# A change to a kernel

A Trainium2 kernel in raw Bass. Each change is traced through the code before it is run; then its result is given, and at the end why.

## The inputs

From the reference program:

~~~python
D_MODEL = 1024
BATCH = 1
SEQ = 256
DEPTH = 2
HEAD_DIM = 64
A_HEADS = 8
A_KV = 2
B_HEADS = 8
B_KV = 2
C_HEADS = 16
D_FF = 2816
GRID_W = 64
Q_BLOCK = 128
WINDOW = 128
NA_KH = 8
NA_KW = 16
ROPE_THETA = 10000.0
EPS = 1e-6
EVEN_IN = (A_HEADS + 2 * A_KV + B_HEADS + 2 * B_KV) * HEAD_DIM
EVEN_OUT = (A_HEADS + B_HEADS) * HEAD_DIM
ODD_IN = 3 * C_HEADS * HEAD_DIM
ODD_OUT = C_HEADS * HEAD_DIM
NEG_INF = -1e30
DEPTH_2 = 1
N_META = 16
BLK = 128
META_BLK = BLK
MLA_HEADS = 6
MLA_Q_RANK = 256
MLA_KV_RANK = 128
MLA_NOPE = 64
MLA_ROPE = 32
MLA_V = 64
DIFF_HEADS = 4
DIFF_QK = 32
DIFF_V = 2 * DIFF_QK
SWA_HEADS = 6
SWA_KV_HEADS = 2
SWA_HD = 64
REL_BUCKETS = 32
REL_MAX_DIST = 128
N_BIAS_HEADS = DIFF_HEADS + SWA_HEADS
D_FF_2 = -(-(8 * D_MODEL) // (3 * 256)) * 256
NEG_INF_2 = -1e30
D_IN = sum(IN_WIDTHS)
IN_OFFSETS = tuple(sum(IN_WIDTHS[:i + 1]) for i in range(len(IN_WIDTHS) - 1))
D_MIX = MLA_HEADS * MLA_V + DIFF_HEADS * DIFF_V + SWA_HEADS * SWA_HD
def setup_inputs(seed=0):
    out = dict(first_inputs(seed))
    for name, value in second_inputs(seed + 1).items():
        if name != "x":
            out[name + "_2"] = value
    return out
def setup_inputs(seed=0):
    import zlib
    import numpy as np
    out = dict(_drawn_inputs(seed))
    spreads = {}
    factors = {'a_q_norm': 5.744,
     'a_k_norm': 6.304,
     'b_sink': 8.0,
     'c_rel_bias': 2.761,
     'attn_norm_2': 3.943,
     'mla_q_norm_2': 8.0,
     'mla_kv_norm_2': 8.0,
     'diff_lambda_2': 64.0,
     'diff_subln_2': 39.177,
     'swa_sinks_2': 43.236,
     'ffn_norm_2': 4.041,
     'final_norm_2': 8.119}
    for name, (base, spread) in spreads.items():
        noise = np.random.default_rng([zlib.crc32(name.encode()), seed]).standard_normal(out[name].shape)
        drawn = base * np.exp(spread * noise) if base else spread * noise
        out[name] = __import__('jax').numpy.asarray(drawn.astype(out[name].dtype))
    for name, factor in factors.items():
        out[name] = (out[name] * factor).astype(out[name].dtype)
    return out
~~~

## The kernel

This version passes the check below. Parts that the changes do not touch are left out, as marked.

~~~python
import math
from contextlib import ExitStack
import numpy as np
import concourse.bass as bass
from concourse import mybir
F32 = mybir.dt.float32
F32R = mybir.dt.float32r
ACT = mybir.ActivationFunctionType
ALU = mybir.AluOpType
AX = mybir.AxisListType
P = 128
D = 1024
SEQ = 256
TT = SEQ // P
KT = D // P
FF = 2816
FT = FF // P
RING = 6
BLK = 1024
# ... lines 20 to 22 left out
GRID_W = 64
ROWS = SEQ // GRID_W
KH, KW = 8, 16
META = 16
KEYS2 = SEQ + META
KEY_AT = (0, P + META)
META_AT = P
SEEN = (P + META, KEYS2)
# ... lines 31 to 33 left out
N_BIAS = 10
REACH = KEYS2 - 1
NB_DIST = REACH + SEQ + 1
# ... lines 37 to 54 left out
M_DK, M_DV, M_SK, M_SV, M_CKV, M_KR, M_KRR, M_TMP1, M_TMP2, M_V, M_SQ, M_ROT = (
    0, 256, 512, 640, 768, 896, 928, 1056, 1088, 1120, 1504, 1632)
MWORK = 2144
MROWS = 64
# ... lines 59 to 108 left out
def constants():
    parts = constant_parts()
# ... lines 111 to 160 left out
N_PB = 4
ALL_UNITS = EVEN_U + ODD_U + SECOND_U
SECOND_PAIRS = [SECOND_U[i:i + 2] for i in range(0, len(SECOND_U), 2)]
# ... lines 164 to 198 left out
def build(nc, a, out):
    ctx = ExitStack()
    with ctx:
        def sb(name, shape, dt=F32):
            return ctx.enter_context(nc.sbuf_tensor("sb_" + name, shape, dt))
        def sem(name):
            return ctx.enter_context(nc.semaphore(name))
        w_raw = sb("w_raw", [P, RING, BLK])
        w_hi = sb("w_hi", [P, RING, BLK], F32R)
# ... lines 208 to 237 left out
        dist_dram = nc.dram_tensor("dist_dram", [N_BIAS, 2, NB_DIST], F32, kind="Internal").ap()
        near_dram = nc.dram_tensor("near_dram", [16, GRID_W, 2 * ROWS - 1, GRID_W], F32, kind="Internal").ap()
        far_dram = nc.dram_tensor("far_dram", [N_BIAS, SEQ, KEYS2], F32, kind="Internal").ap()
        gu = ctx.enter_context(nc.psum_tensor("gu", [P, 2, 2, 512], F32))
# ... lines 242 to 304 left out
        k_gain, sub_gain = head_gain[:, 0:HD], head_gain[:, HD:2 * HD]
        loaded = [sem(f"loaded{i}") for i in range(RING)]
        gain_rows_loaded, gain_turned, gain_ready = sem("gain_rows_loaded"), sem("gain_turned"), sem("gain_ready")
# ... lines 308 to 314 stand in the diff
        row_squares = sem("row_squares")
        sums_added, sums_made, mean_ready = sem("sums_added"), sem("sums_made"), sem("mean_ready")
        last_squares, last_gained, low_ready, high_ready, low_stored = (
            sem("last_squares"), sem("last_gained"), sem("low_ready"), sem("high_ready"), sem("low_stored"))
        rows_made, rows_copied, x_scaled = sem("rows_made"), sem("rows_copied"), sem("x_scaled")
        k_turned, k_copied, chunk_ready = sem("k_turned"), sem("k_copied"), sem("chunk_ready")
        latent_scaled, rot_copied, diff_scaled, diff_turned = sem("latent_scaled"), sem("rot_copied"), sem("diff_scaled"), sem("diff_turned")
        rot_half, w_qb_loaded = sem("rot_half"), sem("w_qb_loaded")
        meta_squares, meta_rstd, meta_xn_ready, meta_turned = sem("meta_squares"), sem("meta_rstd"), sem("meta_xn_ready"), sem("meta_turned")
        meta_hi, meta_split, out_squares, out_rstd = sem("meta_hi"), sem("meta_split"), sem("out_squares"), sem("out_rstd")
        half_copied, gu_summed, tanh_done, gated_ready = sem("half_copied"), sem("gu_summed"), sem("tanh_done"), sem("gated_ready")
        hidden_ready, hidden_hi, hidden_split = sem("hidden_ready"), sem("hidden_hi"), sem("hidden_split")
        y_first, dve_step, y_bank = sem("y_first"), sem("dve_step"), sem("y_bank")
        proj_ready, head_sums, head_rstd, prep_done = sem("proj_ready"), sem("head_sums"), sem("head_rstd"), sem("prep_done")
        meta_ready, job_done, job_copied = sem("meta_ready"), sem("job_done"), sem("job_copied")
        meta_exchanged = sem("meta_exchanged")
        scores_ready, max_ready, exp_ready = sem("scores_ready"), sem("max_ready"), sem("exp_ready")
        probs_ready, probs_turned, probs_t_ready = sem("probs_ready"), sem("probs_turned"), sem("probs_t_ready")
        pv_done, out_hi, out_split = sem("pv_done"), sem("out_hi"), sem("out_split")
        last_gain_loaded = sem("last_gain_loaded")
        q_table_loaded, even_row_made, even_row_copied = sem("q_table_loaded"), sem("even_row_made"), sem("even_row_copied")
        raw_copied, swapped, q_half, q_ready = sem("raw_copied"), sem("swapped"), sem("q_half"), sem("q_ready")
        keys_squared = sem("keys_squared")
        qk_ready, odd_row_made, odd_row_copied = sem("qk_ready"), sem("odd_row_made"), sem("odd_row_copied")
        near_gathered, near_loaded, near_masked, near_stored = sem("near_gathered"), sem("near_loaded"), sem("near_masked"), sem("near_stored")
        lam_sums, lam_exp, dist_done, dist_ready = sem("lam_sums"), sem("lam_exp"), sem("dist_done"), sem("dist_ready")
        tables_ready, diff_hi, diff_split = sem("tables_ready"), sem("diff_hi"), sem("diff_split")
        row_made, row_copied, scaled = sem("row_made"), sem("row_copied"), sem("scaled")
        expanded, ident_loaded = sem("expanded"), sem("ident_loaded")
        diff_copied, latent_made = sem("diff_copied"), sem("latent_made")
        latent_copied, latent_loaded = sem("latent_copied"), sem("latent_loaded")
# ... lines 346 to 361 left out
        MIX = {
# ... lines 363 to 384 left out
        def _(sp):
# ... lines 386 to 390 left out
            def ffn_loads(n0, gate, up, down):
# ... lines 392 to 397 left out
                def rows(n, slot, f):
                    src = down[bass.ds(f * P, P), :].rearrange("p (k c) -> p k c", k=1)
# ... lines 400 to 402 left out
                first = 0
                if n0 == 0:
# ... lines 405 to 408 left out
                    first = 1
# ... lines 410 to 420 left out
            for step in PLAN:
                if step[0] == "ffn":
                    ffn_loads(FIRST[step[1]], *FFN_W[step[2]])
                if step[0] == "mix":
                    w_in, groups, w_out, _, _ = MIX[step[2]]
# ... lines 426 to 435 left out
                    if step[2] == "second":
# ... lines 437 to 448 left out
                        for h0, h1 in SWA_PAIRS:
                            if h1 - h0 == 1:
                                load(n, n % RING, w_in_v[:, :, IN2_SQ + HD * h0:IN2_SQ + HD * h0 + P], (KT, P))
                            else:
                                sp.wait_ge(lo_done, n - RING + 1)
                                dst = w_raw[:, n % RING, :].rearrange("p (k c) -> p k c", k=KT)
                                for i, h in enumerate((h0, h1)):
                                    c0 = IN2_SQ + HD * h
                                    sp.dma_start(dst[:, :, HD * i:HD * i + HD], w_in_v[:, :, c0:c0 + HD]).then_inc(loaded[n % RING], 16)
# ... lines 458 to 477 left out
        def _(pool):
# ... lines 479 to 483 left out
            def sum_inner_squares():
                acc = sq_acc[:, 1, :]
                pool.wait_ge(inner_squares, 2)
                chain(nc.gpsimd.tensor_tensor(acc, inner_sq[:, 0, :], inner_sq[:, 1, :], ALU.add))
                pool.wait_ge(inner_squares, 3)
                chain(nc.gpsimd.tensor_tensor(acc, acc, inner_sq[:, 2, :], ALU.add))
                pool.wait_ge(inner_squares, 4)
                chain(nc.gpsimd.tensor_tensor(acc, acc, inner_sq[:, 3, :], ALU.add))
                nc.gpsimd.tensor_tensor(acc[:, 0:SEQ], acc[:, 0:SEQ], acc[:, SEQ:2 * SEQ], ALU.add).then_inc(inner_added, 1)
            def power(dst, src, rows=P):
                return nc.gpsimd.tensor_tensor(dst, src, minus_half[0:rows, :].broadcast_to([rows, src.shape[1]]), ALU.pow)
# ... lines 495 to 500 stand in the diff
                    return
                if j == 7:
                    sum_inner_squares()
                pool.wait_ge(mean_ready, i)
                if j == 7:
# ... lines 506 to 510 left out
                    chain(nc.gpsimd.tensor_scalar(m7, m7, 1.0, EPS, ALU.mult, ALU.add))
# ... lines 512 to 515 left out
            def rows_rstd(done, count, rows, c, sem_out):
                pool.wait_ge(done, count)
                chain(nc.gpsimd.tensor_scalar(mean_sq[0:rows, c:c + 1], sq_sum[0:rows, c:c + 1], 1.0 / D, EPS, ALU.mult, ALU.add))
# ... lines 519 to 524 left out
            def scale_latents():
# ... lines 526 to 536 left out
                nc.gpsimd.tensor_scalar(v, v, hrstd[0:MROWS, 4:5], None, ALU.mult).then_inc(latent_scaled, 1)
# ... lines 538 to 562 left out
            def axial_keys():
# ... lines 564 to 567 left out
                parts = lambda z: z.rearrange("p (h a c) -> p h a c", h=2, a=2)
# ... lines 569 to 595 left out
            def expand_biases():
# ... lines 597 to 599 left out
                for at, key, n in ((KEY_AT[0], 0, P), (KEY_AT[1], P, P), (META_AT, -META, META)):
                    table_at = 0 if at == META_AT else NB_DIST
                    src = bass.AP(dist_dram.tensor, table_at + REACH + key, [[2 * NB_DIST, N_BIAS], [-1, SEQ], [1, n]])
                    pool.dma_start(far_dram[:, :, at:at + n], src).then_inc(expanded, 16)
            def near_table():
                pool.wait_ge(x_updated, 4 * INDEX[2] + 4)
                n_rows = 2 * ROWS - 1
                for r in range(n_rows):
                    src = bass.AP(a["c_rel_bias"].tensor, (KH - ROWS + r) * 31 + KW - 1, [[15 * 31, 16], [-1, GRID_W], [1, GRID_W]])
# ... lines 609 to 661 left out
            def load_biases(b0, n):
                pool.wait_ge(expanded, 16 * 3)
                pool.wait_ge(near_stored, 64)
                for b in range(b0, b0 + n):
                    if b >= N_BT:
                        pool.wait_ge(max_ready, LAST_OF_BIAS[b - N_BT] + 1)
                    for i in range(2):
                        if b < 16:
                            dst = bias_t[GRID_W * i:GRID_W * (i + 1), b % N_BT, :, 0:SEQ]
                            src = bass.AP(near_dram.tensor, (b * GRID_W * (2 * ROWS - 1) + ROWS - 1 - i) * GRID_W,
                                          [[(2 * ROWS - 1) * GRID_W, GRID_W], [-2 * GRID_W, TT], [1, SEQ]])
                        else:
                            dst = bias_t[:, b % N_BT, i, 0:SEEN[i]]
                            head = b - 16 if b < 16 + DIFF_H else DIFF_H + SWA_ORDER[b - 16 - DIFF_H]
                            src = far_dram[head, i * P:(i + 1) * P, 0:SEEN[i]]
# ... lines 677 to 719 left out
            chain(nc.gpsimd.tensor_scalar(mean_sq[:, c + 1:c + 2], last_means[:, 0:1], last_means[:, 1:2], EPS, ALU.add, ALU.add))
            power(rstd[:, c + 1:c + 2], mean_sq[:, c + 1:c + 2]).then_inc(out_rstd, 1)
        @block.scalar
        def _(act):
            def split_hi(n, slot, loads, w=BLK, first=False):
                act.wait_ge(loaded[slot], 16 * loads)
                if not first:
                    act.wait_ge(block_used, n - RING + 1)
                nc.scalar.activation(w_hi[:, slot, 0:w], w_raw[:, slot, 0:w], ACT.Copy).then_inc(hi_done, 1)
            def split_any(n):
                if n < BLOCKS:
                    split_hi(n, n % RING, loads_of(n), WIDTH_OF[n], n < RING)
            def norm(j):
                i, g = INDEX[j], GAIN_COL[j]
                if j == 0:
# ... lines 735 to 753 stand in the diff
                    act.wait_ge(gain_ready, 3)
                for b in range(4):
                    act.wait_ge(x_updated, 4 * i + b + 1)
                    for k in (2 * b, 2 * b + 1):
                        nc.scalar.activation(act_t[:, k, 0:SEQ], x[:, k, :], ACT.Copy, scale=gain_t[:, g + k:g + k + 1]).then_inc(h_hi, 1)
# ... lines 759 to 769 left out
            def meta_to_hi():
                act.wait_ge(meta_turned, 1)
                src = y[:, 2, 0:KT * META].rearrange("p (k c) -> p k c", k=KT)
                for d in range(2):
                    ins = nc.scalar.activation(meta_v[:, :, d, d, :], src, ACT.Copy)
                ins.then_inc(meta_hi, 1)
            def final_norm():
# ... lines 777 to 782 left out
                act.wait_ge(block_used, BLOCKS)
# ... lines 784 to 786 left out
                nc.scalar.activation(xn[:, 1, 0:512], xn[:, 1, 0:512], ACT.Copy, scale=rstd[:, c + 1:c + 2]).then_inc(low_ready, 1)
                act.wait_ge(low_ready, 1)
                act.dma_start(out[0, P:2 * P, 0:512], xn[:, 1, 0:512]).then_inc(low_stored, 16)
            def copy_half(n, b, w):
                act.wait_ge(block_used, n + 1)
                nc.scalar.activation(halves[:, b, w, :], gu[:, b, w, SEQ:2 * SEQ], ACT.Copy).then_inc(half_copied, 1)
# ... lines 793 to 795 left out
            def hidden_to_hi(tile, n_free, b, h=None):
                act.wait_ge(hidden_ready, tile + 1)
                if n_free is not None:
                    act.wait_ge(block_used, n_free + 1)
                nc.scalar.activation(hid_t[:, b if h is None else h, 0, :], hidden[:, b, :], ACT.Copy).then_inc(hidden_hi, 1)
# ... lines 801 to 820 left out
                        def split(c):
                            split_hi(base + c, (n0 + 3 * b + c) % RING, i + loads_of(n0 + 3 * b + c))
# ... lines 823 to 864 left out
            def copy_probs(un):
                act.wait_ge(probs_turned, un.t + 1)
                if un.u >= SECOND_U[0].u:
                    first = un if un.diff or un.t % 2 == 0 else ALL_UNITS[un.u - 1]
# ... lines 869 to 927 left out
            def exchange(c0, w, src):
                nc.scalar.activation(mwork[32:MROWS, c0:c0 + w], src[0:32, :], ACT.Copy)
                return nc.scalar.activation(mwork[0:32, c0:c0 + w], src[32:MROWS, :], ACT.Copy)
            def second_mix(n0):
                t0 = RSTD_COL[7]
                over_rms = [rstd[:, t0 + t:t0 + t + 1] for t in range(TT)]
                used = MIX["second"][4]
                def split(m):
                    split_any(n0 + AHEAD + m)
                for m in range(4):
                    split(m)
                act.wait_ge(block_used, n0 + 4)
                exchange(M_DK, 512, y[:, 1, :]).then_inc(meta_exchanged, 1)
                act.wait_ge(rstd_ready, INDEX[7] + 1)
                for t in range(TT):
                    ins = nc.scalar.activation(wcol(t, S_DK, 512), gu[:, 0, t, :], ACT.Copy, scale=over_rms[t])
                ins.then_inc(proj_ready, 1)
                split(4)
                act.wait_ge(rows_made, 1)
                nc.scalar.activation(row7, y[:, 0, 0:SEQ], ACT.Copy)
                nc.scalar.activation(row6, y[:, 0, SEQ:2 * SEQ], ACT.Copy).then_inc(rows_copied, 1)
                split(5)
                for c in range(2):
                    act.wait_ge(k_turned, c + 1)
                    nc.scalar.activation(kt[:, c, :], y[:, 2 + c, 0:KEYS2], ACT.Copy).then_inc(k_copied, 1)
# ... lines 953 to 956 left out
                for j, pair in enumerate(SECOND_PAIRS):
                    if j:
                        for un in SECOND_PAIRS[j - 1]:
                            if un.t is not None:
# ... lines 961 to 970 stand in the diff
                        act.wait_ge(block_used, n0 + 12)
                        exchange(M_SK, 256, gu[:, 0, 1, 0:256]).then_inc(meta_exchanged, 1)
                        for t in range(TT):
                            ins = nc.scalar.activation(wcol(t, S_SK, 256), gu[:, 1, 1, t * SEQ:(t + 1) * SEQ], ACT.Copy, scale=over_rms[t])
                        ins.then_inc(proj_ready, 1)
                    if j == 3:
                        act.wait_ge(k_turned, 3)
                        nc.scalar.activation(kt[:, 2, :], gu[:, 1, 1, 0:KEYS2], ACT.Copy).then_inc(k_copied, 1)
                    if j < 4:
                        split(8 + 2 * j)
                    for step in {4: (0, 1, 2), 5: (7, 8), 6: (10, 11, 12)}.get(j, ()):
# ... lines 982 to 988 left out
                    if j == 6:
                        for i in range(2):
                            act.wait_ge(diff_turned, i + 1)
                            nc.scalar.activation(out_pair("second", 3 + i)[:, 0:SEQ], y[:, diff_bank(i), 0:SEQ], ACT.Copy).then_inc(diff_hi, 1)
# ... lines 993 to 995 left out
                    if j == 1:
                        act.wait_ge(proj_ready, used + 2)
                        for c0, w, s0, to in ((S_CQ, 256, 0, q_latent), (S_CKV, P, 2, kv_latent)):
# ... lines 999 to 1005 stand in the diff
                        split(9 + 2 * j)
                    for step in {4: (3, 5), 5: (9,)}.get(j, ()):
                        latent_copy(step)
# ... lines 1009 to 1012 left out
            def even_mix(n0):
                t0 = RSTD_COL[1]
                over_rms = [rstd[:, t0 + t:t0 + t + 1] for t in range(TT)]
                split_any(n0 + AHEAD)
                meta_to_hi()
                split_any(n0 + AHEAD + 1)
                act.wait_ge(rstd_ready, INDEX[1] + 1)
                act.wait_ge(block_used, n0 + 2)
                for t in range(TT):
                    ins = nc.scalar.activation(wcol(t, 2 * P, 2 * P), gu[:, 1, 0, t * SEQ:(t + 1) * SEQ], ACT.Copy, scale=over_rms[t])
                ins.then_inc(proj_ready, 1)
                act.wait_ge(even_row_made, 1)
                nc.scalar.activation(row6, y[:, 0, 0:SEQ], ACT.Copy).then_inc(even_row_copied, 1)
                split_any(n0 + AHEAD + 2)
# ... lines 1027 to 1029 left out
                act.wait_ge(block_used, n0 + 4)
                for t in range(TT):
                    ins = nc.scalar.activation(wcol(t, 0, 2 * P), gu[:, 0, 0, t * SEQ:(t + 1) * SEQ], ACT.Copy, scale=over_rms[t])
                ins.then_inc(proj_ready, 1)
                def raw(c):
                    act.wait_ge(block_used, n0 + 4 + c + 1)
# ... lines 1036 to 1041 left out
                def split(c):
                    split_any(n0 + AHEAD + 4 + c)
                def keys(i):
# ... lines 1045 to 1047 left out
                    nc.scalar.activation(kt[:, at:at + 2, 0:SEQ], gu[:, 1, 1, :].rearrange("p (a c) -> p a c", a=2), ACT.Copy).then_inc(job_copied, 1)
                keys(0)
                raw(0)
                act.wait_ge(proj_ready, 2)
# ... lines 1052 to 1076 left out
            def mix(kind, n0):
# ... lines 1078 to 1083 left out
                _, groups, _, units, g0 = MIX[kind]
# ... lines 1085 to 1127 left out
        def _(dve):
# ... lines 1129 to 1133 left out
            def split_lo(n, slot, w=BLK):
                dve.wait_ge(hi_done, n + 1)
                nc.vector.tensor_tensor(w_lo[:, slot, 0:w], w_raw[:, slot, 0:w], w_hi[:, slot, 0:w].bitcast(F32),
                                        ALU.subtract).then_inc(lo_done, 1)
            def split_any(n):
                if n < BLOCKS:
                    split_lo(n, n % RING, WIDTH_OF[n])
            def gain_columns():
                dve.wait_ge(gain_turned, 1)
                nc.vector.tensor_copy(gain_t[:, 0:2 * KT], gu[:, 1, 1, 0:2 * KT]).then_inc(gain_ready, 1)
            def other_gains():
                dve.wait_ge(gain_turned, 2)
                nc.vector.tensor_copy(gain_t[:, 2 * KT:9 * KT], y[:, 3, 2 * KT:9 * KT]).then_inc(gain_ready, 1)
                dve.wait_ge(gain_ready, 2)
                g6, g7 = KT * GAIN_AT[6], KT * GAIN_AT[7]
                nc.vector.tensor_tensor(gain_t[:, 9 * KT:10 * KT], gain_t[:, g6:g6 + KT], gain_t[:, g7:g7 + KT], ALU.mult).then_inc(gain_ready, 1)
            def to_x(version, b, scale):
# ... lines 1151 to 1153 left out
                else:
                    if b < 3:
                        dve.wait_ge(y_bank, 3 * (version - 1) + b + 1)
                    else:
                        dve.wait_ge(block_used, BLOCKS_BEFORE[version])
                    src = mixed({2: "even", 5: "odd", 7: "second"}.get(version, "ffn"), b)
                    if version == 7 and b == 0:
                        dve.wait_ge(x_scaled, 2)
                    ins = nc.vector.scalar_tensor_tensor(out=x_bank(b), in0=src, scalar=scale, in1=x_bank(b), op0=ALU.mult, op1=ALU.add)
                ins.then_inc(x_updated, 1)
            def to_lo(j, b):
                i, g = INDEX[j], GAIN_COL[j]
                for k in (2 * b, 2 * b + 1):
                    dve.wait_ge(h_hi, 8 * i + k + 1)
# ... lines 1168 to 1186 stand in the diff
                to_lo(j, 0)
                to_x(i, 2, scale)
                to_lo(j, 1)
# ... lines 1190 to 1192 left out
            def add_squares(j):
                i, acc = INDEX[j], sq_acc[:, 0, :]
                dve.wait_ge(squares, 4 * i - 2)
                chain(nc.vector.tensor_tensor(acc, x_sq[:, 0, :], x_sq[:, 1, :], ALU.add))
                dve.wait_ge(squares, 4 * i - 1)
                chain(nc.vector.tensor_tensor(acc, acc, x_sq[:, 2, :], ALU.add))
                dve.wait_ge(squares, 4 * i)
                chain(nc.vector.tensor_tensor(acc, acc, x_sq[:, 3, :], ALU.add))
                nc.vector.tensor_tensor(acc[:, 0:SEQ], acc[:, 0:SEQ], acc[:, SEQ:2 * SEQ], ALU.add).then_inc(sums_added, 1)
            def mean_of(j):
                dve.wait_ge(sums_made, INDEX[j])
                c = RSTD_COL[j]
                if j == 7:
                    c6 = RSTD_COL[INNER]
                    nc.vector.tensor_scalar(mean_sq[:, c6:c6 + TT], y[:, 0, 0:TT], 1.0 / D, EPS, ALU.mult, ALU.add)
# ... lines 1208 to 1223 left out
            def meta_to_lo():
                dve.wait_ge(meta_hi, 1)
                src = y[:, 2, 0:KT * META].rearrange("p (k c) -> p k c", k=KT)
# ... lines 1227 to 1329 left out
                def split(i):
                    split_any(n0 + AHEAD + i)
# ... lines 1332 to 1393 left out
            def chunk_out(c, n0):
                dve.wait_ge(block_used, n0 + CHUNK_BLOCK[c] + 1)
                nc.vector.scalar_tensor_tensor(out=qt[:, c, :], in0=gu[:, CHUNK_BANK[c], 1, 0:SEQ], scalar=(DQK if c < 2 else HD) ** -0.5,
                                               in1=row7, op0=ALU.mult, op1=ALU.mult).then_inc(chunk_ready, 1)
            def turn_rot(i):
# ... lines 1399 to 1404 left out
                nc.vector.tensor_tensor(qt[0:rows, 8 + i, :], tmp[:, 0:SEQ], tmp[:, SEQ:], ALU.add).then_inc(rot_copied, 1)
            def copy_second_probs(j):
                first, un = SECOND_PAIRS[j]
# ... lines 1408 to 1410 left out
                dve.wait_ge(pv_done, first.t)
                nc.vector.tensor_copy(prob_t[:, un.t % 2, 0:2 * SEQ], y[:, turn_bank(un), :]).then_inc(probs_t_ready, 1)
            def second_mix(n0):
# ... lines 1414 to 1429 stand in the diff
                dve.wait_ge(rows_copied, 1)
                chunk_out(0, n0)
                split(4)
# ... lines 1433 to 1484 left out
            def scores(un):
# ... lines 1486 to 1492 left out
                src = gu[:, un.u % 2, 0, :]
# ... lines 1494 to 1606 left out
            def mix(kind, n0):
                _, groups, _, units, _ = MIX[kind]
# ... lines 1609 to 1629 left out
            for step in PLAN:
                if step[0] in ("ffn", "mix"):
                    next_n = FIRST[step[1] + (2 if step[0] == "mix" else 1)] + AHEAD if step[1] < 10 else BLOCKS
                if step[0] == "norm":
# ... lines 1634 to 1637 left out
                    if j == 0:
                        for n in range(2, AHEAD - 1):
                            split_lo(n, n)
                        for b in range(4):
                            to_x(0, b, scale)
                        split_lo(AHEAD - 1, AHEAD - 1)
                    else:
                        split_any(next_n - 2)
                    if j > 0 and j in MEANS_AT_ONCE:
                        mean_of(j)
                    if j > 0:
                        split_any(next_n - 1)
# ... lines 1650 to 1652 left out
                if step[0] == "mix":
                    mix(step[2], FIRST[step[1]])
                    scale = 1.0
# ... lines 1656 to 1664 stand in the diff
                pe.wait_ge(gain_rows_loaded, 16)
                nc.tensor.transpose(gu[:, 1, 1, 0:2 * KT], gain_rows[0:2 * KT, :], ident[0:2 * KT, 0:2 * KT]).then_inc(gain_turned, 1)
                pe.wait_ge(x_loaded, 16 * TT)
# ... lines 1668 to 1677 left out
            def column_sums(j):
                pe.wait_ge(sums_added, INDEX[j])
                if j == 7:
                    pe.wait_ge(inner_added, 1)
                for s in range(2 if j == 7 else 1):
                    for t in range(TT):
                        ins = nc.tensor.matmul(y[:, 0, s * TT + t:s * TT + t + 1], sq_acc[:, s, t * P:(t + 1) * P],
                                               ones[:, 0:1], start=True, stop=True)
                ins.then_inc(sums_made, 1)
            def first_tile(n, j):
                i = INDEX[j]
                for k in range(KT):
                    pe.wait_ge(h_split, 8 * i + k + 1)
                    for w in range(2):
                        s = (n + w) % RING
                        if k == 0:
                            pe.wait_ge(lo_done, n + w + 1)
                        cols = slice(k * P, (k + 1) * P)
                        parts = [(w_hi, 2 * SEQ), (w_lo, SEQ)]
                        if k == KT - 1:
                            parts.reverse()
                        for q, (part, width) in enumerate(parts):
                            ins = nc.tensor.matmul(gu[:, 0, w, 0:width], part[:, s, cols], act_t[:, k, 0:width],
                                                   start=(k == 0 and q == 0), stop=(k == KT - 1 and q == 1))
                        if k == KT - 1:
# ... lines 1703 to 1709 stand in the diff
                def low(w, ks):
                    pe.wait_ge(lo_done, w + 1)
                    for k in ks:
                        ins = nc.tensor.matmul(gu[:, 0, w, 0:SEQ], w_lo[:, w, k * P:(k + 1) * P], act_t[:, k, 0:SEQ], start=False, stop=(k == KT - 1))
# ... lines 1714 to 1726 stand in the diff
                    pe.wait_ge(lo_done, n + w + 1)
                    if not isinstance(tile, int) or tile >= 2:
                        pe.wait_ge(gu_summed, tile * 2 + (w - 3))
                    for k in range(KT):
# ... lines 1731 to 1733 left out
                        parts = [(w_hi, 2 * SEQ), (w_lo, SEQ)]
                        if k == KT - 1:
                            parts.reverse()
                        for i, (part, width) in enumerate(parts):
                            ins = nc.tensor.matmul(gu[:, b, w, 0:width], part[:, s, cols], act_t[:, k, 0:width],
                                                   start=(k == 0 and i == 0), stop=(k == KT - 1 and i == 1))
                    ins.then_inc(block_used, 1)
            def cols_block(n, slot, rhs_hi, rhs_lo, first):
                s = slot % RING
                pe.wait_ge(lo_done, n + 1)
                for b in range(4):
                    for c in range(2):
                        cols = slice((2 * b + c) * P, (2 * b + c + 1) * P)
                        for i, (part, rhs) in enumerate(((w_hi, rhs_hi), (w_hi, rhs_lo), (w_lo, rhs_hi))):
                            ins = nc.tensor.matmul(y[:, b, c * SEQ:(c + 1) * SEQ], part[:, s, cols], rhs,
                                                   start=(first and c == 0 and i == 0), stop=False, skip_group_check=True)
                ins.then_inc(block_used, 1)
# ... lines 1751 to 1757 left out
            def half_block(n, kind, at, banks):
# ... lines 1759 to 1761 left out
                pe.wait_ge(lo_done, n + at + 1)
# ... lines 1763 to 1768 left out
                if banks[-1] == 3:
                    ins.then_inc(block_used, 1)
# ... lines 1771 to 1826 left out
            def ffn(n0, tile0, j):
# ... lines 1828 to 1873 left out
                parts = [(hid_t[:, h, 0, :], hid_t[:, h, 1, :]) for h in (1, 0, 2)]
                done = lambda f: pe.wait_ge(hidden_split, tile0 + FT - 3 + f + 1)
# ... lines 1876 to 1879 left out
            def project(kind, n0, j):
                _, groups, _, _, g0 = MIX[kind]
                for g, (c0, w) in enumerate(groups):
                    if g >= 2:
                        pe.wait_ge(proj_ready, g0 + g - 1)
                    for q in range(4):
                        n = n0 + 4 * g + q
                        s = n % RING
                        pe.wait_ge(lo_done, n + 1)
# ... lines 1889 to 1898 left out
                        ins.then_inc(block_used, 1)
# ... lines 1900 to 1908 left out
            def second_rows(n0, first, blocks, w, tokens, metas, free=()):
# ... lines 1910 to 1912 left out
                for q in range(blocks):
                    n = n0 + first + q
                    s = n % RING
                    pe.wait_ge(lo_done, n + 1)
                    for kk in range(per):
                        k = per * q + kk
                        if first == 0:
                            pe.wait_ge(h_split, 8 * INDEX[7] + k + 1)
                        for t in range(TT):
                            hi = act_t[:, k, t * P:(t + 1) * P]
                            lo = act_t[:, k, SEQ + t * P:SEQ + (t + 1) * P]
                            dst, fresh = tokens[t]
# ... lines 1925 to 1932 stand in the diff
                        for dst, fresh, c0 in metas:
                            for i, part in enumerate((w_hi, w_lo)):
                                ins = nc.tensor.matmul(dst, both, part[:, s, kk * w + c0:kk * w + c0 + dst.shape[1]],
                                                       start=(fresh and k == 0 and i == 0), stop=(k == KT - 1 and i == 1), skip_group_check=True)
                    ins.then_inc(block_used, 1)
                    yield q
            def second_chunk(c, n0):
                n = n0 + CHUNK_BLOCK[c]
                s = n % RING
                pe.wait_ge(lo_done, n + 1)
                if c == 1:
                    pe.wait_ge(proj_ready, MIX["second"][4] + 1)
# ... lines 1945 to 1951 stand in the diff
                    cols = slice(k * P, (k + 1) * P)
                    hi, lo = act_t[:, k, 0:SEQ], act_t[:, k, SEQ:]
                    for i, (part, rhs) in enumerate(((w_hi, hi), (w_hi, lo), (w_lo, hi))):
                        ins = nc.tensor.matmul(gu[:, CHUNK_BANK[c], 1, 0:SEQ], part[:, s, cols], rhs,
                                               start=(k == 0 and i == 0), stop=(k == KT - 1 and i == 2))
                ins.then_inc(block_used, 1)
# ... lines 1958 to 1989 left out
            def second_turn(j):
# ... lines 1991 to 1996 left out
                for t in range(TT):
                    if units[0].diff:
                        src = prob[:, units[0].u % N_PB, t, META_AT:META_AT + META]
                        dst = y[0:META, 1 - turn_bank(units[0]), t * P:(t + 1) * P]
                    else:
                        both = meta_prob[:, META_PROB[units[0].u], :, :, :].rearrange("p h t c -> p (h t c)")
                        src = both[:, t * META:(t + 3) * META]
# ... lines 2004 to 2288 left out
            def second_mix(n0):
                used = MIX["second"][4]
                pe.wait_ge(meta_split, 1)
                for q in second_rows(n0, 0, 4, 512, [(gu[:, 0, t, :], True) for t in range(TT)], [(y[0:MROWS, 1, :], True, 0)]):
# ... lines 2293 to 2301 left out
                pe.wait_ge(proj_ready, used + 1)
                pe.wait_ge(meta_ready, 1)
                for c in range(2):
                    second_keys(y[:, 2 + c, :], S_DK + P * c, M_DK + P * c).then_inc(k_turned, 1)
                second_chunk(1, n0)
                second_scores(0)
# ... lines 2308 to 2314 stand in the diff
                        second_values(j - 1)
                    if j < 2:
                        next(latents)
                    if j == 2:
# ... lines 2319 to 2335 stand in the diff
                        next(latents)
                    if j == 1:
                        next(keys)
# ... lines 2339 to 2342 left out
                    for step in {4: (3, 4, 5), 5: (9,)}.get(j, ()):
# ... lines 2344 to 2364 left out
            def mix(kind, n0, j):
# ... lines 2366 to 2373 left out
                order = OUT_ORDER[kind]
                for i in range(KT - 2):
                    half_block(n, kind, i, (2, 3))
# ... lines 2377 to 2384 stand in the diff
                if step[0] == "ffn":
                    ffn(FIRST[step[1]], FT * step[2], j)
                if step[0] == "mix":
# ... lines 2388 to 2407 left out
~~~

## The check

Each version is built for the chip and then run in the instruction-level simulator with its race detector on. The run must end, and the outputs must be finite and agree with the reference within bounds. A version can fail by a data race, a semaphore race, a deadlock, NaN or inf, wrong values, a read of memory that it has not written, or a refusal by the build. The simulator fills memory that was never written with NaN and refuses most reads of bytes that still belong to an earlier tile.

## Change 1, to the kernel above

~~~diff
--- before.py
+++ after.py
@@ -308,7 +308,7 @@
         gains_loaded, ones_set = sem("gains_loaded"), sem("ones_set")
         bias_loaded = [sem(f"bias_loaded{i}") for i in range(N_BT)]
         x_loaded, consts_loaded, stored, dist_stored = sem("x_loaded"), sem("consts_loaded"), sem("stored"), sem("dist_stored")
-        hi_done, lo_done, block_used = sem("hi_done"), sem("lo_done"), sem("block_used")
+        hi_done, lo_done, block_used, half_hi = sem("hi_done"), sem("lo_done"), sem("block_used"), sem("half_hi")
         squares, pool_step, rstd_ready, xn_ready = sem("squares"), sem("pool_step"), sem("rstd_ready"), sem("xn_ready")
         x_turned, h_hi, h_split, x_updated = sem("x_turned"), sem("h_hi"), sem("h_split"), sem("x_updated")
         inner_squares, inner_added = sem("inner_squares"), sem("inner_added")
@@ -495,6 +495,8 @@
             def norm_rstd(j):
                 i, c = INDEX[j], RSTD_COL[j]
                 if j == 0:
+                    pool.wait_ge(loaded[0], 16)
+                    nc.gpsimd.tensor_copy(w_hi[:, 0, BLK // 2:BLK], w_raw[:, 0, BLK // 2:BLK]).then_inc(hi_done, 1)
                     pool.wait_ge(row_squares, TT)
                     chain(nc.gpsimd.tensor_scalar(mean_sq[:, c:c + TT], sq_sum[:, c:c + TT], 1.0 / D, EPS, ALU.mult, ALU.add))
                     power(rstd[:, c:c + TT], mean_sq[:, c:c + TT]).then_inc(rstd_ready, 1)
@@ -735,19 +737,25 @@
                     c = RSTD_COL[0]
                     def squares_of(t):
                         nc.scalar.activation(xn[:, t, :], x_rows[:, t, :], ACT.Square, accum_out=sq_sum[:, c + t:c + t + 1]).then_inc(row_squares, 1)
-                    act.wait_ge(x_loaded, 16 * TT)
-                    squares_of(0)
-                    act.wait_ge(gain_ready, 1)
-                    for b in range(4):
+                    def gained(b):
                         act.wait_ge(x_turned, b + 1)
                         for e in range(2):
                             k = 2 * b + e
                             nc.scalar.activation(act_t[:, k, 0:SEQ], y[:, b, e * SEQ:(e + 1) * SEQ], ACT.Copy, scale=gain_t[:, g + k:g + k + 1]).then_inc(h_hi, 1)
-                        if b in (1, 2):
-                            split_any(b - 1)
+                    act.wait_ge(gain_ready, 1)
+                    gained(0)
+                    act.wait_ge(loaded[0], 16)
+                    nc.scalar.activation(w_hi[:, 0, 0:BLK // 2], w_raw[:, 0, 0:BLK // 2], ACT.Copy).then_inc(half_hi, 1)
+                    gained(1)
+                    act.wait_ge(hi_done, 1)
+                    split_any(1)
+                    gained(2)
+                    gained(3)
                     for n in range(2, AHEAD - 1):
                         split_any(n)
-                    squares_of(1)
+                    act.wait_ge(x_loaded, 16 * TT)
+                    for t in range(TT):
+                        squares_of(t)
                     split_any(AHEAD - 1)
                     return
                 if j == 1:
@@ -961,10 +969,10 @@
                                 finish_unit(un)
                     if j == 1:
                         act.wait_ge(block_used, n0 + 10)
-                        exchange(M_CKV, 96, gu[:, 0, 1, 416:512])
+                        exchange(M_CKV, 96, gu[:, 0, 1, 416:512]).then_inc(meta_exchanged, 1)
                         exchange(M_CKV + 96, 64, gu[:, 1, 1, 416:480]).then_inc(meta_exchanged, 1)
-                        act.wait_ge(meta_ready, 2)
                         for t in range(TT):
+                            act.wait_ge(meta_ready, 2 + t)
                             ins = nc.scalar.activation(wcol(t, S_CQ, 416), gu[:, t, 1, 0:416], ACT.Copy, scale=over_rms[t])
                         ins.then_inc(proj_ready, 1)
                     if j == 2:
@@ -999,7 +1007,7 @@
                             for t in range(TT):
                                 ins = nc.scalar.activation(to[:, t * w:(t + 1) * w], wcol(t, c0, w), ACT.Square, accum_out=hsum[:, s0 + t:s0 + t + 1])
                             ins.then_inc(head_sums, 1)
-                        act.wait_ge(meta_ready, 2)
+                        act.wait_ge(meta_ready, 3)
                         nc.scalar.activation(mwork[0:MROWS, M_SQ:M_SQ + P], mwork[0:MROWS, M_CKV:M_CKV + P], ACT.Square,
                                              accum_out=hsum[0:MROWS, 4:5]).then_inc(head_sums, 1)
                     if j < 3:
@@ -1168,19 +1176,22 @@
                     nc.vector.scalar_tensor_tensor(out=act_t[:, k, SEQ:], in0=x[:, k, :], scalar=gain_t[:, g + k:g + k + 1],
                                                    in1=act_t[:, k, 0:SEQ].bitcast(F32), op0=ALU.mult, op1=ALU.subtract).then_inc(h_split, 1)
             def opening_lo(b):
-                dve.wait_ge(h_hi, 2 * b + 2)
                 for e in range(2):
                     k = 2 * b + e
+                    dve.wait_ge(h_hi, 2 * b + 2)
                     nc.vector.scalar_tensor_tensor(out=act_t[:, k, SEQ:], in0=y[:, b, e * SEQ:(e + 1) * SEQ],
                                                    scalar=gain_t[:, GAIN_COL[0] + k:GAIN_COL[0] + k + 1],
                                                    in1=act_t[:, k, 0:SEQ].bitcast(F32), op0=ALU.mult, op1=ALU.subtract).then_inc(h_split, 1)
             def boundary(j, scale):
                 i = INDEX[j]
                 if j == 0:
-                    for b in range(4):
-                        opening_lo(b)
-                        if b in (1, 2):
-                            split_lo(b - 1, b - 1)
+                    opening_lo(0)
+                    opening_lo(1)
+                    dve.wait_ge(half_hi, 1)
+                    split_lo(0, 0)
+                    opening_lo(2)
+                    opening_lo(3)
+                    split_lo(1, 1)
                     return
                 to_x(i, 0, scale)
                 to_x(i, 1, scale)
@@ -1414,16 +1425,15 @@
                 def split(m):
                     split_any(n0 + AHEAD + m)
                 def add_metas(i):
-                    dve.wait_ge(meta_exchanged, i + 1)
-                    parts = [[(M_DK, 512, y[:, 1, :])], [(M_CKV, 96, gu[:, 0, 1, 416:512]), (M_CKV + 96, 64, gu[:, 1, 1, 416:480])],
-                             [(M_SK, 256, gu[:, 0, 1, 0:256])]][i]
-                    for c0, w, src in parts:
+                    parts = [[(1, M_DK, 512, y[:, 1, :])], [(2, M_CKV, 96, gu[:, 0, 1, 416:512]), (3, M_CKV + 96, 64, gu[:, 1, 1, 416:480])],
+                             [(4, M_SK, 256, gu[:, 0, 1, 0:256])]][i]
+                    for done, c0, w, src in parts:
+                        dve.wait_ge(meta_exchanged, done)
                         z = mwork[0:MROWS, c0:c0 + w]
-                        ins = nc.vector.tensor_tensor(z, src[0:MROWS, :], z, ALU.add)
-                    ins.then_inc(meta_ready, 1)
-                for m in range(2):
-                    split(m)
+                        nc.vector.tensor_tensor(z, src[0:MROWS, :], z, ALU.add).then_inc(meta_ready, 1)
+                split(0)
                 mean_of(7)
+                split(1)
                 split(2)
                 add_metas(0)
                 split(3)
@@ -1656,9 +1666,8 @@
             final_norm()
         @block.tensor
         def _(pe):
-            def busy_start():
-                pe.wait_ge(ones_set, 1)
-                for _ in range(10):
+            def busy(n):
+                for _ in range(n):
                     nc.tensor.matmul(gu[:, 1, 0, 0:P], ones, ones, start=True, stop=True)
             def first_transposes():
                 pe.wait_ge(ident_loaded, 16)
@@ -1703,7 +1712,10 @@
                             ins.then_inc(block_used, 1)
             def opening_tile():
                 def high(w, ks):
-                    pe.wait_ge(hi_done, w + 1)
+                    if w == 0 and ks[0] == 0:
+                        pe.wait_ge(half_hi, 1)
+                    else:
+                        pe.wait_ge(hi_done, w + 1)
                     for k in ks:
                         pe.wait_ge(h_split, k + 1)
                         nc.tensor.matmul(gu[:, 0, w, :], w_hi[:, w, k * P:(k + 1) * P], act_t[:, k, :], start=(k == 0), stop=False)
@@ -1714,13 +1726,12 @@
                     if k == KT - 1:
                         ins.then_inc(block_used, 1)
                 high(0, range(0, 4))
+                high(1, range(0, 4))
                 low(0, range(0, 4))
-                high(0, range(4, 6))
-                high(1, range(0, 6))
-                low(1, range(0, 6))
-                for w in range(2):
-                    high(w, range(6, KT))
-                    low(w, range(4 if w == 0 else 6, KT))
+                high(0, range(4, KT))
+                high(1, range(4, KT))
+                low(0, range(4, KT))
+                low(1, range(0, KT))
             def gate_up(n, slot, tile, b, between=None, at=0):
                 for w in range(2):
                     s = (slot + w) % RING
@@ -1925,8 +1936,8 @@
                             for i, (lhs, part) in enumerate(((hi, w_hi), (hi, w_lo), (lo, w_hi))):
                                 ins = nc.tensor.matmul(dst, lhs, part[:, s, kk * w:(kk + 1) * w],
                                                        start=(fresh and k == 0 and i == 0), stop=(k == KT - 1 and i == 2), skip_group_check=True)
-                    if first == 0 and q == 3:
-                        column_sums(7)
+                        if first == 0 and k == KT - 2:
+                            column_sums(7)
                     for kk in range(per):
                         k = per * q + kk
                         both = meta_t[:, k * 4 * META:k * 4 * META + MROWS]
@@ -1945,7 +1956,7 @@
                 if c == 2:
                     pe.wait_ge(proj_ready, MIX["second"][4] + 3)
                 if c == 3:
-                    pe.wait_ge(meta_ready, 3)
+                    pe.wait_ge(meta_ready, 4)
                 if c == 4:
                     pe.wait_ge(k_copied, 3)
                 for k in range(KT):
@@ -2308,7 +2319,7 @@
                 latents = second_rows(n0, 6, 4, 416, [(gu[:, t, 1, 0:416], True) for t in range(TT)],
                                       [(gu[0:MROWS, 0, 1, 416:512], False, 256), (gu[0:MROWS, 1, 1, 416:480], False, 352)], [(chunk_ready, 2)])
                 keys = second_rows(n0, 10, 2, 256, [(gu[:, 1, 1, t * SEQ:(t + 1) * SEQ], t == 0) for t in range(TT)],
-                                   [(gu[0:MROWS, 0, 1, 0:256], True, 0)], [(proj_ready, used + 2), (meta_ready, 2)])
+                                   [(gu[0:MROWS, 0, 1, 0:256], True, 0)], [(proj_ready, used + 2), (meta_ready, 3)])
                 next(latents)
                 for j in range(len(SECOND_PAIRS)):
                     if j:
@@ -2319,17 +2330,17 @@
                         next(keys)
                     if j == 3:
                         pe.wait_ge(proj_ready, used + 3)
-                        pe.wait_ge(meta_ready, 3)
+                        pe.wait_ge(meta_ready, 4)
                         pe.wait_ge(chunk_ready, 3)
                         second_keys(gu[:, 1, 1, :], S_SK, M_SK).then_inc(k_turned, 1)
                         second_chunk(3, n0)
-                    for step in {4: (0, 1, 2), 5: (6, 7), 6: (10, 11)}.get(j, ()):
+                    for step in {4: (0, 1), 5: (6, 7), 6: (10, 11)}.get(j, ()):
                         latent(step)
                     if j == 7:
                         half_block(n0 + IN2_BLOCKS, "second", 2, (0, 1))
                     if j + 1 < len(SECOND_PAIRS):
                         second_scores(j + 1)
-                    for step in {5: (8,), 6: (12,)}.get(j, ()):
+                    for step in {4: (2,), 5: (8,), 6: (12,)}.get(j, ()):
                         latent(step)
                     second_turn(j)
                     if j == 0:
@@ -2377,8 +2388,10 @@
                 last = [out_pair(kind, k) for k in order[KT - 2:]]
                 last_cols(n + KT - 2, [(z[:, 0:SEQ], z[:, SEQ:]) for z in last],
                           [(f, b) for b in range(4) for f in range(2)], lambda f: out_ready(kind, KT - 2 + f), kind)
-            busy_start()
+            pe.wait_ge(ones_set, 1)
+            busy(14)
             first_transposes()
+            busy(1)
             for step in PLAN:
                 if step[0] == "norm":
                     j = step[1]
~~~

### Trace

1. Hunks in order.
   - Semaphores: `half_hi` is added.
   - Pool `norm_rstd(0)`: copies `w_hi[:, 0, 512:1024]` from `w_raw` and increments `hi_done`.
   - ACT `norm(0)`: columns 0:512 of block 0 go to `half_hi`, the order of `gained`, the splits and `squares_of` changes, and block 0's `split_any` goes.
   - ACT `second_mix`: an extra `meta_exchanged` increment, `meta_ready` 2+t inside the t loop, and the Square's wait becomes 3.
   - DVE `opening_lo` and `boundary(0)`: a wait per element, and a new order of `split_lo(0)` and `split_lo(1)`.
   - DVE `add_metas`: one wait and one increment per part. `mean_of(7)` moves ahead of `split(1)`.
   - PE: `busy(n)`, a reordered `opening_tile`, `column_sums(7)` after k=6, `meta_ready` constants raised by one in four places, latent step 2 moved behind `second_scores(5)`, and `busy(14)`/`busy(1)`.

2. Block 0's high part. Pool writes columns 512..1023 after `loaded[0]` reaches 16, and ACT writes columns 0..511 after the same wait. The ranges are disjoint. The load count of block 0 sits in omitted lines (`ffn_loads`, `loads_of`), so whether 16 is the whole block is not visible; nothing printed shows two DMAs for it. A reload of slot 0 requires `lo_done` 1 (`n - RING + 1` with n=6). `split_lo(0, 0)` produces that after waiting for `half_hi` 1 and `hi_done` 1, so both copies have finished reading `w_raw`.

3. Is the Pool operand legal? Both sides are SBUF. The Trainium skill's GPSIMD page lists `tensor_copy` among its memory operations; only PSUM is barred. The destination is F32R, as for ACT's Copy, and the low part is `w_raw - w_hi`, so the residual is taken from whatever was stored. The skill does not say how Pool rounds to F32R.

4. Can two increments meet one `hi_done` wait? Pool makes 0→1. ACT does `act.wait_ge(hi_done, 1)` before `split_any(1)`, which makes 1→2. So value 1 can come only from Pool, and 2, 3, … come from ACT in order. PE's `high(1, …)` waits for 2 and `split_lo(1, 1)` waits for 2. No ambiguity.

5. PE opening order.
   - `high(0, 0..3)`: `half_hi` 1, columns 0..511, which ACT wrote.
   - `high(1, 0..3)`: `hi_done` 2.
   - `low(0, 0..3)`: `lo_done` 1.
   - `high(0, 4..7)`: `ks[0]` is 4, so it waits for `hi_done` 1, columns 512..1023, which Pool wrote.
   - Then `high(1, 4..7)`, `low(0, 4..7)` and `low(1, 0..7)` under `lo_done` 2.
   
   The start flag is set once per bank (0,w), at k=0 over 512 columns. Every low follows its bank's k=0 high. Each (w,k) occurs once: high 0..3 and 4..7 for both, low 0..3 and 4..7 for w=0, 0..7 for w=1. `block_used` comes at k=7 of w=0, then of w=1, each the last matmul of its bank.

6. Can the opening deadlock?
   - ACT: `gained(0)`, half copy, `gained(1)` (`h_hi` 4), `hi_done` 1, block 1, `gained(2)`, `gained(3)`.
   - DVE: `opening_lo(0)` and `(1)` need `h_hi` 2 and 4, then `half_hi` and `hi_done` 1, `lo_done` 1, then `h_hi` 6 and 8, then `split_lo(1, 1)`.
   - Pool's copy waits only on the load, placed ahead of `row_squares`. ACT makes `row_squares` after `gained(3)`, and Pool's copy does not depend on it.
   - PE's last need, `lo_done` 2, depends on none of the opening matmuls.
   
   No cycle. The repeated `h_hi` wait in `opening_lo` changes nothing, and it still keeps DVE off `y[:, b]` until ACT has read both halves.

7. `squares_of`. Both trips now follow `act.wait_ge(x_loaded, 16 * TT)`, so the removed early wait is replaced. `squares_of(1)` stood at this same place. No printed line writes `x_rows` or `xn[:, 0]` before it. `row_squares` still reaches 2.

8. `busy(1)` after the transposes writes bank (1,0). The printed transposes write (1,1) and y, and DVE's `gain_columns` reads (1,1), another bank. `ones_set` is waited for before `busy(14)`, so `ones` is written.

9. Meta counts.
   - ACT increments `meta_exchanged`: DK→1, CKV first 96→2, CKV last 64→3, SK→4.
   - DVE's `done` is 1, 2, 3, 4, and `meta_ready` becomes 1, 2, 3, 4.
   - ACT reads `gu[:, 0, 1, 0:416]` after 2 and `gu[:, 1, 1, 0:416]` after 3.
   
   Is there an ACT/DVE bank collision, which the Trainium skill's PSUM page says raises an error even for read against read? DVE's add on bank (0,1) runs while ACT exchanges from (1,1): different banks. DVE's add on (1,1) follows ACT's exchange there, and ACT's read of (1,1) waits for 3. Closed by `act.wait_ge(meta_ready, 2 + t)`.

10. Readers of the new counts. The Square reads `M_CKV:M_CKV + P`, 128 columns, crossing the 96 boundary, and waits for 3. `keys` reuses both banks and waits for 3. Chunk 3 and `second_keys` of SK wait for 4. The DK keys still wait for 1. Other readers of `M_KR` lie in omitted lines, so a stale constant there cannot be excluded or shown.

11. `column_sums(7)` at k=6. For `first == 0`, four blocks give per=2, so k=6 is q=3, kk=0, and it is called once. It writes y bank 0 with start set; the open groups are in gu (0,t) and y bank 1, so their bits survive. Its waits are `sums_added` and `inner_added`. The x updates out of y bank 0 precede the DVE sum in the data flow (updates, squares, sum), so the bank has been read. The squares come from x, not from this projection, so nothing waits on k=7.

12. `mean_of(7)` ahead of `split(1)`. DVE waits for `sums_made`, so PE must reach q=3, needing `lo_done` for block n0+3. Before this DVE has split up to n0+AHEAD-1, and `split(0)` gives n0+AHEAD. AHEAD is omitted, but the opening splits `range(2, AHEAD - 1)` and then `AHEAD - 1` once each besides 0 and 1, so AHEAD is at least 3 and n0+3 is covered. `split(0)` is also ACT's first split. No cycle.

13. Latent step 2 behind `second_scores(5)`. ACT's `latent_copy(2)` stands in the first group for j=4, so could `second_scores(5)` need ACT work that comes after it? At j=5 step 8 and at j=6 step 12 have exactly this shape: PE issues them after `second_scores(6)` and `(7)`, while ACT copies 8 and 12 in its first group. The new case has the same slots. Step order 0, 1, 2, 3 on PE is kept, so counts on `latent_made` keep their meaning. Keys for the windowed heads are turned at j=3, and steps up to 12 follow, so pair 5 should not read latents. The bodies of `latent` and `second_scores` are left out, so bank use there is not checked.

14. Weighing. The riskiest new access is DVE's `split_lo(0, 0)` reading two halves written by two engines, closed by `half_hi` 1 together with `hi_done` 1. The renumbering is consistent in every printed place. What remains is in omitted lines: block 0's load count, other `meta_ready` waits, and the latent bodies. No fault is found, so the forecast is a pass.

Verdict before the run: it passes the check (chance of passing: 80 in 100).

### Result

The version passed the check. It also gave the right result on a Trainium2 chip.

## Why change 1 passed

A near version failed with a data race:

~~~text
PsumBankConflict: PSUM bank conflict (core 0): DVE READ(y) and the earlier Activation READ(y) both use PSUM bank 4, partitions 0-31, and nothing orders them: the earlier instruction is Activation instruction #10 and engine DVE is only synchronized with Activation instructions through #9.
Prior Instruction I-952 : ACT Activation out=[dt.float32r@sb_act_t_set+512:[[4096, 128], [1, 256]]] in=[dt.float32@y_set+256:[[2048, 128], [1, 256]], 0, dt.float32@sb_gain_t_set+1:[[80, 128], [1, 1]], 0] func=ActivationFunctionType.Copy  update:S[h_hi]++1
[cut]
~~~

From that version to this one:

~~~diff
--- before.py
+++ after.py
@@ -1179,5 +1179,5 @@
                 for e in range(2):
                     k = 2 * b + e
-                    dve.wait_ge(h_hi, k + 1)
+                    dve.wait_ge(h_hi, 2 * b + 2)
                     nc.vector.scalar_tensor_tensor(out=act_t[:, k, SEQ:], in0=y[:, b, e * SEQ:(e + 1) * SEQ],
                                                    scalar=gain_t[:, GAIN_COL[0] + k:GAIN_COL[0] + k + 1],
~~~

The easiest place to break was `opening_lo`, which this change rewrites. For each b, ACT's `gained(b)` reads two halves of one bank, `y[:, b, e * SEQ:(e + 1) * SEQ]` for e=0 and e=1, and increments `h_hi` once per half. DVE reads the same bank for its low part. The kept line is `dve.wait_ge(h_hi, 2 * b + 2)`: DVE reads bank b only after both ACT reads of it have completed. ACT's next reads are in bank b+1, so the two engines stay in different banks.

The near version had `dve.wait_ge(h_hi, k + 1)`. At b=0, e=0 that is 1, so DVE could read the first half while ACT read the second. The message names that access: ACT's read at `y_set+256`, gain column 1, hence k=1, with DVE synchronized only through the instruction before it. The bytes are disjoint, but the bank is shared. The message gives the rule, and the Trainium skill's PSUM page states it too: ScalarE and VectorE reads of one bank and quadrant collide even at disjoint columns.

The other risk, block 0's split between Pool and ACT, is held by DVE's waits for `half_hi` 1 and `hi_done` 1 before `split_lo(0, 0)` subtracts; `act.wait_ge(hi_done, 1)` before `split_any(1)` makes sure that the first `hi_done` is Pool's.

The trace in hindsight. The forecast was right. Step 6 decided the risky place: it says the repeated `h_hi` wait "still keeps DVE off `y[:, b]` until ACT has read both halves", which is the condition that the near version drops, though step 14 ranks `split_lo(0, 0)` as riskiest. Recounted: `h_hi` 2, 4, 6, 8 for b=0..3; `hi_done` 1 from Pool, 2 from ACT; `meta_exchanged` and `meta_ready` 1 to 4; k=6 gives q=3, kk=0. Step 1 miscounts: the diff raises `meta_ready` constants by one in three places on PE (chunk 3, `keys`, and j=3), and the fourth is ACT's Square, which step 1 lists separately. Step 8 calls the transposes into y printed, but only the one into (1,1) is; those into y stand in left-out lines. Neither slip touches the verdict, and no other step is contradicted by the printed code. Steps 2, 10, 12 and 13 rested partly on left-out lines: block 0's load count, other `meta_ready` readers, `AHEAD`, the latent bodies. The pass settles these doubts for the checker, and the right result on the chip agrees. Step 3's doubt about Pool's F32R rounding stays unstated by the skill, but the results were right.

To carry over. When a wait between ScalarE and VectorE reads of PSUM is made finer or moved, check that it still covers every read the other engine makes in that bank and quadrant, not only the columns being consumed.
